# A change to a kernel

A Trainium2 kernel in raw Bass. Each change is traced through the code before it is run; then its result is given, and at the end why.

## The inputs

From the reference program:

~~~python
D_MODEL = 1024
BATCH = 1
SEQ = 256
DEPTH = 1
D_MIX = D_MODEL
D_MLSTM = D_MIX // 2
D_DIFF = D_MIX - D_MLSTM
ML_HEADS = 4
ML_HD = D_MLSTM // ML_HEADS
CONV_W = 4
CHUNK = 128
DA_HEADS = 4
DA_VD = D_DIFF // DA_HEADS
DA_QD = DA_VD // 2
Q_BLOCK = 128
REL_BUCKETS = 32
REL_MAX_DIST = 128
N_GROUPS = 4
EXP_PER_GROUP = 8
N_EXPERTS = N_GROUPS * EXP_PER_GROUP
TOP_K_FINE = 2
D_FF_EXP = 512
EPS = 1e-6
SUBLN_EPS = 1e-5
IN_COLS = 3 * D_MLSTM + 3 * D_DIFF
DEPTH_2 = 2
SSD_D_INNER = D_MODEL
SSD_HEADDIM = 64
SSD_HEADS = SSD_D_INNER // SSD_HEADDIM
SSD_GROUPS = 2
SSD_HPG = SSD_HEADS // SSD_GROUPS
SSD_STATE = 128
SSD_CONV = 4
SSD_CHUNK = 128
SSD_CONV_DIM = SSD_D_INNER + 2 * SSD_GROUPS * SSD_STATE
RET_HEADS = 4
RET_QK_DIM = 128
RET_HEAD_V = D_MODEL // RET_HEADS
RET_CHUNK = 128
ROPE_BASE = 10000.0
ATT_Q_HEADS = 16
ATT_KV_HEADS = 2
ATT_GROUP = ATT_Q_HEADS // ATT_KV_HEADS
ATT_HEAD_DIM = D_MODEL // ATT_Q_HEADS
WINDOW = 128
ATT_BLOCK = 128
N_BRANCH = 3
D_FF = 2816
def setup_inputs(seed=0):
    out = dict(first_inputs(seed))
    for name, value in second_inputs(seed + 1).items():
        if name != "x":
            out[name + "_2"] = value
    return out
def setup_inputs(seed=0):
    import zlib
    import numpy as np
    out = dict(_drawn_inputs(seed))
    spreads = {}
    factors = {'b_rg': 2.87, 'attn_sinks_2': 6.082}
    for name, (base, spread) in spreads.items():
        noise = np.random.default_rng([zlib.crc32(name.encode()), seed]).standard_normal(out[name].shape)
        drawn = base * np.exp(spread * noise) if base else spread * noise
        out[name] = __import__('jax').numpy.asarray(drawn.astype(out[name].dtype))
    for name, factor in factors.items():
        out[name] = (out[name] * factor).astype(out[name].dtype)
    return out
~~~

## The kernel

This version passes the check below. Parts that the changes do not touch are left out, as marked.

~~~python
from contextlib import ExitStack, contextmanager
import math
import concourse.bass as bass
import numpy as np
from concourse import mybir
P = 128
T = 256
TT = T // P
D = 1024
KT = D // P
UNIT = 2048
SLOTS = 6
# ... lines 13 to 21 left out
QUAD = 4
QUADS = EXPERTS // QUAD
LAM_INIT = 0.8 - 0.6 * math.exp(-0.3 * 0)
EPS = 1e-6
# ... lines 26 to 31 left out
CONV_T = 12
RET_H = 4
ATT_H = 16
ATT_D = 64
# ... lines 36 to 52 left out
FIRST = [("g2", KT), ("convw", 16), ("convb", 4), ("mnorm", 4), ("mskip", 4), ("wgate", 12 * GATE_ROWS),
         ("bi", 1), ("bf", 1), ("lam", 256), ("danorm", 1), ("wroute", KT * 36), ("broute", 36),
# ... lines 55 to 59 left out
    out, at = {}, 0
# ... lines 61 to 64 left out
def place(jobs, banks):
    where, uses = {}, [0] * banks
    for i, name in enumerate(jobs):
        if name is None:
            continue
# ... lines 70 to 74 left out
FIRST_JOBS = ([f"n1.{i}" for i in range(4)]
# ... lines 76 to 78 left out
              + ["kd.1", "gcol", "bc.0", "bc.1"]
# ... lines 80 to 83 left out
              + [f"out.{n}.{t}" for n in range(2) for t in range(2)]
              + [f"n2.{i}" for i in range(4)] + ["route", "rank"])
PROJECTIONS = [f"{s}.{i}" for s in ("c", "v", "qd", "kd", "vd", "z") for i in range(2)]
OUT_SPLIT = [f"out.{n}.{u}" for u in range(2) for n in range(2)]
FIRST_SPLIT = PROJECTIONS[1:] + OUT_SPLIT
# ... lines 89 to 99 stand in the diff
            ("d_var", 1), ("ym", 1), ("y_lo", 1), ("unit_lo", 1), ("dn", 1), ("ym", 1), ("y_lo", 1), ("unit_lo", 1), ("y_lo", 1), ("unit_lo", 1),
# ... lines 101 to 107 stand in the diff
def with_skips(jobs):
    return [n for job in jobs for n in ([None, job] if job in [f"f1.in.{i}.a" for i in SKIPPED] else [job])]
LAYER_JOBS = ([f"f1.n.{i}" for i in range(4)] + with_skips(ffn_in_jobs("f1"))
              + [f"f1.out.{n}.{t}" for n in range(2) for t in range(2)]
# ... lines 112 to 171 left out
    def bank(self, job):
        return self.where[job][0]
# ... lines 174 to 177 left out
    def full(self, job):
        return self.full_sems[self.bank(job)]
    def free(self, job):
        return self.free_sems[self.bank(job)]
    def filled(self, job):
        return self.full(job), self.count(job, 1)
    def drained(self, job):
        return self.free(job), self.count(job, 1)
    def claim(self, pe, job):
        b, use = self.where[job]
        if self.base[b] + use:
            pe.wait_ge(self.free(job), self.count(job, 0))
# ... lines 190 to 194 left out
class Units:
    def __init__(self, landed_sems, parts_sem, units, slots, base, parts_base, B, l=None):
        self.landed_sems, self.parts_sem, self.base, self.B, self.l = landed_sems, parts_sem, base, B, l
# ... lines 198 to 210 left out
    def landed(self, name):
# ... lines 212 to 227 left out
class Flags:
    def __init__(self, make, prefix, per, l=None, before={}):
        self.make, self.prefix, self.per, self.l, self.before = make, prefix, per, l, before
        self.sems, self.raised, self.asked = {}, {}, {}
    def sem(self, name):
        if name not in self.sems:
            self.sems[name] = self.make(f"{self.prefix}{name}")
        return self.sems[name]
    def __getitem__(self, name):
        self.raised[name] = self.raised.get(name, 0) + 1
        return self.sem(name)
    def at(self, name, k=1):
        self.asked[name] = max(k, self.asked.get(name, 0))
        n = k + self.before.get(name, 0)
        assert n > 0, name
        return self.sem(name), (n if self.l is None else self.l * self.per.get(name, 1) + n)
# ... lines 244 to 248 left out
class Progress:
# ... lines 250 to 256 left out
    def sem(self, name):
        if name not in self.loads:
            self.loads[name] = self.make(name)
        return self.loads[name]
# ... lines 261 to 264 left out
    def at(self, name, k=1):
        engine, counts = self.where[name]
        return self.sems[engine], counts[k - 1]
# ... lines 268 to 270 left out
class Chain:
    def __init__(self, engine, sem, base=0, per=0, l=None):
        self.engine, self.sem, self.base, self.per, self.l, self.n = engine, sem, base, per, l, 0
    def __call__(self, ins):
        self.n += 1
        n = self.base + self.n
        ins.then_inc(self.sem, 1)
        self.engine.wait_ge(self.sem, n if self.l is None else self.l * self.per + n)
def bc(ap, shape):
    while len(ap.shape) < len(shape):
        ap = ap.unsqueeze(len(ap.shape))
    return ap.to_broadcast(shape)
def split(ap, n):
    return ap.rearrange("p (n b) -> p n b", n=n)
class Memory:
    def __init__(self, area):
        self.area, self.at, self.high = area, 0, 0
    def take(self, n):
        ap = self.area[:, self.at:self.at + n]
# ... lines 290 to 297 stand in the diff
    pool.tensor_tensor(out, out, minus_half, ALU.pow).then_inc(flag, 1)
def inverse_root(pool, step, out, sums, minus_half, width, eps, flag):
    step(pool.tensor_scalar(out, sums, 1.0 / width, eps, ALU.mult, ALU.add))
    pool.tensor_tensor(out, out, minus_half, ALU.pow).then_inc(flag, 1)
def turn_rows(pe, B, names, ps, src, ident, F, f):
    for job in names:
        B.claim(pe, job)
    for t in range(TT):
        pe.wait_ge(*F.at(f"{f}.xn", t + 1))
        for i, job in enumerate(names):
# ... lines 308 to 329 stand in the diff
def project_columns(pe, B, U, ps, ring, job, unit, moving, ready=None):
    B.claim(pe, job)
    pe.wait_ge(*U.landed(unit))
    w = ring[U.slot(unit)].rearrange("p (k n) -> p k n", k=KT)
    for c in range(2):
        for k in range(KT):
            if ready and c == 0:
                pe.wait_ge(*ready[k])
            mm = pe.matmul(ps[B.bank(job)][:, c * T:(c + 1) * T], w[:, k, c * P:(c + 1) * P], moving[:, k, :],
                           start=k == 0, stop=k == KT - 1)
    mm.then_inc(B.full(job), 1)
def project_rows(pe, B, U, ps, ring, jobs, units, held):
    for u, unit in enumerate(units):
        pe.wait_ge(*U.landed(unit))
        w = ring[U.slot(unit)].rearrange("p (k n) -> p k n", k=KT // 2)
        for t in range(TT):
            if u == 0:
                B.claim(pe, jobs[t])
            for k in range(KT // 2):
                kk = u * (KT // 2) + k
                mm = pe.matmul(ps[B.bank(jobs[t])][:], held[:, kk, t * P:(t + 1) * P], w[:, k, :],
                               start=kk == 0, stop=kk == KT - 1)
# ... lines 352 to 355 left out
def expert_load(sp, m, landed, experts, u, quad):
    block = [u in units for units in BLOCKS].index(True)
    at = BLOCKS[block].index(u) * UNIT
    sp.dma_start(m.expert_slots[slot_of(u)], experts[quad, block, :, at:at + UNIT]).then_inc(landed[landing(u)], 16)
def load_units(sp, U, ring, source, ring_read=None, after_first=None, wait_too=None):
    for i, name in enumerate(U.names):
        if wait_too:
            wait_too(i)
        before = U.before(i)
        if before is not None:
            sp.wait_ge(*U.given_back(U.names[before]))
        elif U.l is not None:
            name_before = U.names[U.last(U.slots[i])]
            sp.wait_ge(*(U.given_back_by_layer_before(name_before) if U.ends[name_before] is None else ring_read))
        sp.dma_start(ring[U.slots[i]], source(i)).then_inc(U.landed_sems[U.slots[i]], 16)
# ... lines 371 to 378 stand in the diff
        earlier = [n for n in FIRST_SPLIT[:FIRST_SPLIT.index(name)] if HIGH_HOME[n] == home]
        if earlier:
            act.wait_ge(*U.given_back(earlier[-1]))
        act.wait_ge(*U.landed(name))
        act.activation(m.high[home], m.ring[U.slot(name)], ACT.Copy).then_inc(F["unit_hi"], 1)
    def evict(job, dst):
        act.wait_ge(*B.filled(job))
        act.activation(dst, split(ps[B.bank(job)][:], 2) if len(dst.shape) == 3 else ps[B.bank(job)][:],
                       ACT.Copy).then_inc(B.free(job), 1)
# ... lines 388 to 394 stand in the diff
    first_unit("v.0")
    act.wait_ge(*F.at("lam_dots", 2))
    act.activation(m.lam[:, 2:4], m.lam[:, 0:2], ACT.Exp).then_inc(F["lam_exp"], 1)
    first_unit("v.1")
# ... lines 399 to 401 left out
    act.wait_ge(*F.at("conv", 4))
    act.activation(m.cv, m.cv, ACT.Silu).then_inc(F["cact"], 1)
# ... lines 404 to 412 left out
    step(act.activation(m.frow[1][0:4, :], m.frow[1][0:4, :], ACT.Exp, scale=-1.0))
# ... lines 414 to 421 left out
    act.activation(m.em, m.gcol[:, 8:16], ACT.Exp, scale=-1.0).then_inc(F["em"], 1)
    for h in range(H1):
        act.wait_ge(*B.drained(f"bc.{h // 2}"))
# ... lines 425 to 442 left out
    def gate(i):
        job = f"z.{i}"
        act.wait_ge(*B.filled(job))
        act.activation(m.ez[:, 2 * i:2 * i + 2, :], split(ps[B.bank(job)][:], 2), ACT.Tanh, scale=0.5).then_inc(B.free(job), 1)
    def whole(c, scale):
        act.activation(m.yhi_first_r[:, c, :], m.yT[:, c, :], ACT.Copy, scale=scale).then_inc(F["y_hi"], 1)
# ... lines 449 to 456 left out
    whole(slice(0, 2), 0.5)
    gate(1)
    act.wait_ge(*F.at("ym", 2))
    whole(slice(2, 4), 0.5)
# ... lines 461 to 463 left out
    whole(slice(4, 8), 1.0)
# ... lines 465 to 469 left out
    act.activation(m.junk, m.x[:, 0, :], ACT.Square, scale=D ** -0.5, accum_out=m.ss[:, 0:1]).then_inc(F["n2.ss"], 1)
# ... lines 471 to 473 left out
    act.wait_ge(*F.at("n2.ss"))
    act.activation(m.junk, m.x[:, 1, :], ACT.Square, scale=D ** -0.5, accum_out=m.ss[:, 1:2]).then_inc(F["n2.ss"], 1)
# ... lines 476 to 481 left out
def raw_columns(copy, eng, B, ps, m, F, odd, t, flag):
    for i in range(odd, 4, 2):
        job = f"n2.{i}"
        eng.wait_ge(*(F.at("xturned", i + 1) if t == 0 else B.filled(job)))
        dst, bank = m.hT[:, 2 * i:2 * i + 2, t * P:(t + 1) * P], half_of(ps, B, job, t)
        ins = copy(dst, bank, ACT.Copy) if odd else copy(dst, bank)
# ... lines 488 to 497 stand in the diff
    inverse_root(pool, step, m.dv, m.dv, m.half[:, 0:8], P, SUBLN_EPS, F["d_rstd"])
    for t in range(TT):
        pool.wait_ge(*F.at("n2.ss", t + 1))
        root_of_mean_of(pool, step, m, m.ss, t, F["n2.rstd"])
# ... lines 502 to 509 stand in the diff
        slot = U.slot(name)
        dve.wait_ge(*F.at("unit_hi", FIRST_SPLIT.index(name) + 1))
        dve.tensor_tensor(m.ring_r[slot], m.ring[slot], m.high[HIGH_HOME[name]].bitcast(F32),
# ... lines 513 to 519 stand in the diff
    first_unit("c.1")
    dve.wait_ge(F.sem("params"), 16)
    for i in range(2):
        dve.tensor_tensor_reduce(m.lamj[:, i * 64:(i + 1) * 64], p["lam"][:, i * 128:i * 128 + 64],
                                 p["lam"][:, i * 128 + 64:i * 128 + 128], 1.0, 0.0, ALU.mult, ALU.add,
                                 m.lam[:, i:i + 1]).then_inc(F["lam_dots"], 1)
    wroute = p["wroute"].rearrange("p (k n) -> p k n", k=KT)
    dve.tensor_tensor(wroute, wroute, bc(p["g2"], [P, KT, 36]), ALU.mult).then_inc(F["wroute"], 1)
    for i in range(2):
# ... lines 529 to 532 left out
        dve.wait_ge(*F.at("pad"))
        for h in (2 * i, 2 * i + 1):
            causal_conv(dve, step, m.cv[:, h, :], m.cpad[:, h, :], p["convw"][:, 4 * h:4 * h + 4],
                        p["convb"][:, h:h + 1], F["conv"])
# ... lines 537 to 548 left out
    dve.wait_ge(*F.at("cact"))
    for h in range(H1):
        dve.tensor_scalar(m.cv[:, h, :], m.cv[:, h, :], p["mskip"][:, h:h + 1], None, ALU.mult).then_inc(F["skip"], 1)
    dve.wait_ge(*F.at("lam_exp"))
# ... lines 553 to 567 left out
        job = f"bc.{i}"
        dve.wait_ge(*B.filled(job))
        spread_and_mask(dve, split(ps[B.bank(job)][:], 2), m.me[:, 2 * i:2 * i + 2, :], m.c["mask"], B.free(job))
    scale = 64 ** -0.5
# ... lines 572 to 574 left out
        job = f"ds0.{c}"
# ... lines 576 to 581 left out
    for hp in range(2):
        for c in range(2):
            job = f"ds1.{hp}.{c}"
            dve.wait_ge(*B.filled(job))
            dst = m.dp[1][:, c, 2 * hp:2 * hp + 2, :]
# ... lines 587 to 591 left out
            dve.tensor_reduce(m.dmax[:, n:n + 2], dst, AX.X, ALU.max, negate=True).then_inc(F["ds_max"], 1)
# ... lines 593 to 616 left out
    for t in range(TT):
        job = f"num.{t}"
        dve.wait_ge(*B.filled(job))
        dve.tensor_tensor(m.hm[:, 4 * t:4 * t + 4, :], split(ps[B.bank(job)][:], 4),
                          bc(m.den[:, 4 * t:4 * t + 4], [P, 4, P]), ALU.mult).then_inc(B.free(job), 1)
# ... lines 622 to 624 left out
        job = f"daT.{i}"
# ... lines 626 to 633 left out
        job = f"hT.{i}"
# ... lines 635 to 661 left out
    dve.tensor_tensor(m.ydh, m.ydh, bc(m.dv, [P, 8, P]), ALU.mult).then_inc(F["dn"], 1)
# ... lines 663 to 665 left out
        job = f"ydT.{i}"
# ... lines 667 to 682 left out
    def normal_rows(t):
        for n in range(2):
            dve.wait_ge(*B.drained(f"out.{n}.{t}"))
        dve.wait_ge(*F.at("n2.rstd", t + 1))
        dve.tensor_scalar(m.xn[:, t, :], m.x[:, t, :], m.ss[:, t:t + 1], None, ALU.mult).then_inc(F["n2.xn"], 1)
    normal_rows(0)
    dve.wait_ge(*F.at("n2.rstd", 2))
# ... lines 690 to 692 left out
def causal_conv(dve, step, out, padded, w, b, flag):
    step(dve.tensor_scalar(out, padded[:, 0:T], w[:, 0:1], b, ALU.mult, ALU.add))
    for j in range(1, 4):
        ins = dve.scalar_tensor_tensor(out=out, in0=padded[:, j:j + T], scalar=w[:, j:j + 1], in1=out,
                                       op0=ALU.mult, op1=ALU.add)
        if j < 3:
            step(ins)
    ins.then_inc(flag, 1)
def later_taps(dve, step, out, padded, w, flag):
    for j in range(1, 4):
        ins = dve.scalar_tensor_tensor(out=out, in0=padded[:, j:j + T], scalar=w[:, j:j + 1], in1=out,
                                       op0=ALU.mult, op1=ALU.add)
        if j < 3:
            step(ins)
    ins.then_inc(flag, 1)
def spread_and_mask(dve, bank, out, mask, flag):
# ... lines 709 to 711 left out
    dve.tensor_tensor(out[:, :, T:T + P], bank[:, :, P:T], both, ALU.add).then_inc(flag, 1)
def centre(dve, step, x, stat, width, flag):
    step(dve.tensor_reduce(stat, x, AX.X, ALU.add, negate=True))
    step(dve.tensor_scalar(stat, stat, 1.0 / width, None, ALU.mult))
    dve.tensor_tensor(x, x, bc(stat, list(x.shape)), ALU.add).then_inc(flag, 1)
def first_tensor(pe, m, ps, B, U, F):
    ident = m.c["ident"]
    ring = m.ring
    pe.wait_ge(F.sem("const_in"), 16)
    turn_rows(pe, B, [f"n1.{i}" for i in range(4)], ps, m.xn, ident, F, "n1")
    def first_unit(name, k):
        pe.wait_ge(*F.at("unit_lo", FIRST_SPLIT.index(name) + 1))
# ... lines 724 to 727 left out
    def turn_tokens(name, src):
        for i in range(2):
            pe.wait_ge(*B.drained(f"{src}.{i}"))
        for t in range(TT):
            job = f"{name}.{t}"
            B.claim(pe, job)
            for h in range(H1):
                mm = pe.transpose(ps[B.bank(job)][:, h * P:(h + 1) * P], m.cols[src][:, h, t * P:(t + 1) * P], ident)
            mm.then_inc(B.full(job), 1)
    def turn_heads(name, src, ready):
        pe.wait_ge(*F.at(ready))
        for i in range(2):
            job = f"{name}.{i}"
            B.claim(pe, job)
            for k in range(2):
                for t in range(TT):
# ... lines 744 to 751 stand in the diff
    pe.wait_ge(F.sem("params"), 16)
    pe.wait_ge(*F.at("cact"))
    for name, w in (("mq", m.p["wmq"]), ("mk", m.p["wmk"])):
        for i in range(2):
# ... lines 756 to 769 left out
    for k in range(12):
        src = m.cols[("mq", "mk", "v")[k // 4]]
        mm = pe.matmul(ps[B.bank("gates")][0:GATE_ROWS, 0:T], wgate[:, k, :], src[:, k % 4, :], start=k == 0, stop=k == 11)
# ... lines 773 to 778 left out
    for half, row in enumerate((m.frow[0], m.frow[5])):
        for t in range(TT):
            o = half * 8 + t * 4
            mm = pe.transpose(ps[B.bank("gcol")][:, o:o + 4], row[0:4, t * P:(t + 1) * P], ident[0:4, 0:4])
    mm.then_inc(B.full("gcol"), 1)
    for i in range(2):
        spread_rows(pe, B, ps, f"bc.{i}", m.frow[4], ident, 4, 2 * i)
# ... lines 786 to 791 left out
    for h in range(H1):
        for c in range(2):
            half = slice(c * 64, c * 64 + 64)
# ... lines 795 to 798 left out
    for hp in range(2):
        for c in range(2):
            B.claim(pe, f"ds1.{hp}.{c}")
        for k in range(2):
            for c in range(2):
                job, half, h = f"ds1.{hp}.{c}", slice(c * 64, c * 64 + 64), 2 * hp + k
# ... lines 805 to 817 left out
        job = f"num.{t}"
# ... lines 819 to 833 left out
    for i in range(3):
        job = f"daT.{i}"
        B.claim(pe, job)
        pe.wait_ge(*F.at("da", 1 if i == 0 else 2))
        for k in range(4):
            src = m.dp[0][:, 0, k, :] if i == 0 else m.dp[1][:, 0, 2 * (i - 1) + k // 2, (k % 2) * P:(k % 2 + 1) * P]
# ... lines 840 to 848 left out
        job = f"dout.{t}"
# ... lines 850 to 866 left out
    def out_part(n, t, u, ks):
        parts = first_unit(f"out.{n}.{u}", KT // 2)
        for k in ks:
            kk = u * (KT // 2) + k
# ... lines 871 to 873 left out
    for half in range(2):
# ... lines 875 to 894 left out
    wroute = m.p["wroute"].rearrange("p (k n) -> p k n", k=KT)
# ... lines 896 to 916 left out
    bank = ps[B.bank(job)]
# ... lines 918 to 922 left out
        mm = pe.matmul(ps[B.bank(job)][:, k * T:(k + 1) * T], ident[0:n, first + k:first + k + 1].to_broadcast([n, P]),
                       rows[0:n, :], start=True, stop=True)
# ... lines 925 to 932 left out
    bank, chosen, before, ones = ps[B.bank("rank")], m.r.chosen, m.c["before"], m.c["ones"][:, 0:P]
# ... lines 934 to 949 left out
        ins = dve.scalar_tensor_tensor(out=r.lg[:, t, :], in0=ps[B.bank("route")][:, t * 36:(t + 1) * 36],
                                       scalar=m.ss[:, t:t + 1], in1=m.p["broute"], op0=ALU.mult, op1=ALU.add)
# ... lines 952 to 956 left out
    full = [P, TT, GROUPS, PER_GROUP]
# ... lines 958 to 963 left out
    step(dve.scalar_tensor_tensor(out=r.le, in0=r.hot1, scalar=NEG, in1=r.le, op0=ALU.mult, op1=ALU.add))
# ... lines 965 to 974 left out
    bank = ps[B.bank("rank")]
    step(dve.scalar_tensor_tensor(out=r.rank, in0=bank[:, 0:64].rearrange("p (t e) -> p t e", t=TT), scalar=1.0,
                                  in1=r.chosen, op0=ALU.add, op1=ALU.mult))
# ... lines 978 to 981 left out
        ins = dve.tensor_tensor(r.ranks[:, t, EXPERTS:PASSES * EXPERTS].rearrange("p (q e) -> p q e", q=PASSES - 1),
                                r.rank[:, t, :].unsqueeze(1).to_broadcast([P, PASSES - 1, EXPERTS]),
                                bc(m.c["first"][:, 1:], [P, PASSES - 1, EXPERTS]), ALU.subtract)
# ... lines 985 to 1005 left out
        ins = dve.tensor_copy(r.gates[:, t, EXPERTS:].rearrange("p (q e) -> p q e", q=PASSES - 1),
                              r.gates[:, t, 0:EXPERTS].unsqueeze(1).to_broadcast([P, PASSES - 1, EXPERTS]))
# ... lines 1008 to 1037 left out
def moe_select(dve, m, out, turn):
    at = turn * QUAD
    cols = m.r.ranks[:, :, bass.ds(at, QUAD)]
    o = out.rearrange("p t (e s) -> p t e s", e=QUAD)
    for t in range(TT):
        ins = dve.tensor_tensor(o[:, t], m.c["slot"].rearrange("p (e s) -> p e s", e=QUAD),
                                bc(cols[:, t, :], [P, QUAD, CAP]), ALU.is_equal)
# ... lines 1045 to 1098 left out
def moe_gather(pe, m, ps, M):
    for g in range(2):
        for k in range(4):
            kk = 4 * g + k
# ... lines 1103 to 1106 left out
def moe_tensor(pe, m, ps, F, M, landed):
    ident = m.c["ident"]
# ... lines 1109 to 1119 left out
    with pe.Fori(0, turns) as i:
        pe.wait_ge(M["hidden"], since(i))
        for first, bank in ((0, GATE), (UP_UNIT, UP)):
# ... lines 1123 to 1144 left out
        def sums(n):
# ... lines 1146 to 1220 left out
def unit_hi(act, m, U, F, names, j, his):
# ... lines 1222 to 1225 left out
def unit_lo(dve, m, U, F, f, names, j, his):
# ... lines 1227 to 1233 left out
def split_columns(pe, B, ps, job, parts, moving, ready=None):
    for c in range(2):
        mm = column_half(pe, B, ps, job, parts, moving, c, ready)
    mm.then_inc(B.full(job), 1)
def column_half(pe, B, ps, job, parts, moving, c, ready=None):
# ... lines 1239 to 1248 left out
    for c, job in enumerate(jobs):
        B.claim(pe, job)
        bank = ps[B.bank(job)]
# ... lines 1252 to 1258 left out
def whole_half(pe, B, U, ps, m, job, unit, t, ready=None, between=None):
# ... lines 1260 to 1283 left out
        job = f"{f}.n.{i}"
# ... lines 1285 to 1290 left out
def turned(B, F, f, i, t):
    return F.at("turned", TURNED_BEFORE[f] + i + 1) if t == 0 else B.filled(f"{f}.n.{i}")
def half_of(ps, B, job, t):
    return split(ps[B.bank(job)][:], 2)[:, :, t * P:(t + 1) * P]
# ... lines 1295 to 1311 left out
        job = f"{f}.out.{n}.{t}"
# ... lines 1313 to 1323 left out
        for kk in (2 * i, 2 * i + 1):
# ... lines 1325 to 1368 left out
def ffn_columns_scalar(act, m, ps, B, F, f, gain, t):
    for i in (1, 3):
        job = f"{f}.n.{i}"
        act.wait_ge(*turned(B, F, f, i, t))
        bank = half_of(ps, B, job, t)
        for k in range(2):
            kk = 2 * i + k
            ins = act.activation(m.hfull[:, kk, t * P:(t + 1) * P], bank[:, k, :], ACT.Copy, scale=gain[:, kk:kk + 1])
        ins.then_inc(F["whole_act"] if t == 0 else B.free(job), 1)
def ffn_parts_scalar(act, m, B, F, f):
    for t in range(TT):
        tokens = slice(t * P, (t + 1) * P)
# ... lines 1381 to 1392 left out
        job = f"{f}.out.{n}.{t}"
# ... lines 1394 to 1402 left out
def ffn_vector(dve, step, m, ps, B, U, F, f, gain, post, next_unit, next_columns, post_landed=None):
# ... lines 1404 to 1437 left out
        job, c = f"{f}.n.{i}", slice(2 * i, 2 * i + 2)
# ... lines 1439 to 1441 left out
def ffn_parts_vector(dve, m, F, f):
    for t in range(TT):
        tokens = slice(t * P, (t + 1) * P)
# ... lines 1445 to 1452 left out
        job = f"{f}.out.{n}.{t}"
# ... lines 1454 to 1468 left out
def root_of_mean_of(pool, step, m, out, t, flag):
    step(pool.tensor_tensor(out[:, t:t + 1], out[:, t:t + 1], m.c["eps"][:, 0:1], ALU.add))
    pool.tensor_tensor(out[:, t:t + 1], out[:, t:t + 1], m.half[:, 0:1], ALU.pow).then_inc(flag, 1)
# ... lines 1472 to 1492 left out
def mix_tensor(pe, m, ps, B, U, F):
    ident, ring = m.c["ident"], m.ring
    moving = [x.rearrange("p t k n -> p k t n") for x in (m.mh_r, m.mhlo_r)]
    def part_rows(job, parts, u, t, held, ready=None, between=None):
        for k in range(KT // 2):
            kk = u * (KT // 2) + k
# ... lines 1499 to 1547 left out
        job = f"xbc.{i}"
# ... lines 1549 to 1568 left out
    def mid_columns(job, held, ready=None):
# ... lines 1570 to 1581 left out
    for half, row in enumerate((m.drow[0], m.drow[1])):
# ... lines 1583 to 1591 left out
        job = f"xst.{i}"
# ... lines 1593 to 1624 left out
        job = f"sy.{i}"
# ... lines 1626 to 1654 left out
        job = f"rT.{i}"
# ... lines 1656 to 1664 left out
        mm = pe.transpose(ps[B.bank("avT")][:, t * P:(t + 1) * P], m.akv[:, T + t * P:T + (t + 1) * P], ident)
# ... lines 1666 to 1668 left out
    def scores(t, groups):
        per, keys = (4, P) if t == 0 else (2, T)
        for g in groups:
            for kv in range(2):
                B.claim(pe, f"as.{t}.{kv}.{g}")
            for k in range(per):
                for kv in range(2):
                    job, half = f"as.{t}.{kv}.{g}", slice(kv * 64, kv * 64 + 64)
# ... lines 1677 to 1703 left out
        job = f"{name}.{b}.{i}"
# ... lines 1705 to 1745 left out
def mix_columns_scalar(act, m, ps, B, F, t):
    for i in range(4):
        act.wait_ge(*turned(B, F, "mx", i, t))
        bank = half_of(ps, B, f"mx.n.{i}", t)
        for k in range(2):
            kk = 2 * i + k
            ins = act.activation(m.mh_r[:, t, kk, :], bank[:, k, :], ACT.Copy, scale=m.lp["gmix"][:, kk:kk + 1])
        ins.then_inc(F["mx.hi"], 1)
def mix_scalar(act, step, m, ps, B, U, F, next_unit, next_columns):
# ... lines 1755 to 1779 left out
    for i in range(6):
        job = f"xbc.{i}"
# ... lines 1782 to 1789 left out
        for n in (2 * i, 2 * i + 1):
            ins = act.activation(m.xc[:, n, :], m.xpad[:, n, 0:T], ACT.Identity, bias=lp["convb"][:, n:n + 1],
                                 scale=lp["convw"][:, 4 * n:4 * n + 1])
# ... lines 1793 to 1809 left out
        job = f"z.{i}"
# ... lines 1811 to 1816 left out
        job = f"cb.{g}"
# ... lines 1818 to 1831 left out
    act.activation(m.omean, m.ov, ACT.Copy, scale=-1.0 / T).then_inc(F["o_mean"], 1)
    step(act.activation(m.oshift, m.ov, ACT.Copy, scale=-T ** -1.5))
    for n in range(TT * RET_H):
        ins = act.activation(m.osqh[:, n, :], m.roh[:, n, :], ACT.Square, scale=T ** -0.5, bias=m.oshift[:, n:n + 1],
                             accum_out=m.ov[:, n:n + 1])
# ... lines 1837 to 1845 left out
    def queries(i):
        job = f"aq.{i}"
        act.wait_ge(*B.filled(job))
        act.activation(m.aq[:, 2 * i:2 * i + 2, :], split(ps[B.bank(job)][:], 2), ACT.Copy,
                       scale=ATT_D ** -0.5).then_inc(B.free(job), 1)
# ... lines 1851 to 1859 left out
        ins = act.activation(m.rgh[:, n, :], m.rgh[:, n, :], ACT.Copy, scale=m.ov[:, n:n + 1])
# ... lines 1861 to 1873 left out
        job = f"g.{b}.{i}"
# ... lines 1875 to 1886 left out
    for i in range(4):
        job = f"rT.{i}"
        act.wait_ge(*B.filled(job))
        for k in range(2):
            n = 2 * i + k
            ins = act.activation(m.yret[:, n, :], ps[B.bank(job)][:, k * T:(k + 1) * T], ACT.Copy,
                                 scale=lp["gret"][:, n:n + 1])
# ... lines 1894 to 1899 left out
        ins = act.activation(m.yhi_r[1][:, k, :], m.zT[:, k, :], ACT.Copy, scale=lp["gssd"][:, k:k + 1])
# ... lines 1901 to 1923 left out
    act.activation(m.srs, m.srs, ACT.Exp, scale=-0.5).then_inc(F["ssd_rs"], 1)
# ... lines 1925 to 1960 left out
    at = 2 * ((i + 2) % 4)
    return m.sg[:, at:at + 2, :]
def turned_probs(eng, m, ps, B, F, t, kv, j, s):
    job = f"ap.0.{kv}.{j}" if t == 0 else f"ap.1.{kv}.{j}.{s}"
# ... lines 1965 to 1969 left out
    dst = m.pT[:, n * 512:(n + 1) * 512]
# ... lines 1971 to 1977 left out
def mix_columns_vector(dve, step, m, ps, B, F, t):
    for i in range(4):
        job = f"mx.n.{i}"
        dve.wait_ge(*F.at("mx.hi", 4 * t + i + 1))
        bank = half_of(ps, B, job, t)
        for k in range(2):
            kk = 2 * i + k
# ... lines 1985 to 2042 left out
    for at in (32, 64, 96):
# ... lines 2044 to 2047 left out
        job = f"rs.{h}"
# ... lines 2049 to 2058 left out
        job, t, g = f"xst.{i}", i // 2, i % 2
# ... lines 2060 to 2064 left out
        job = f"sbc.{i}"
# ... lines 2066 to 2076 left out
        job = f"sy.{i}"
# ... lines 2078 to 2109 left out
        ins = dve.scalar_tensor_tensor(out=m.roh[:, n, :], in0=m.roh[:, n, :], scalar=m.omean[:, n:n + 1],
                                       in1=m.rgh[:, n, :], op0=ALU.add, op1=ALU.mult)
# ... lines 2112 to 2249 left out
def lay_out(sb, both):
# ... lines 2251 to 2264 left out
    with both(F32) as sb_f32:
        m.xn = split(sb_f32("rows", TT * D), TT)
        hT, ring, area = sb_f32("columns", KT * T), sb_f32("ring", SLOTS * UNIT), sb_f32("work", total)
# ... lines 2268 to 2285 left out
    W = Memory(area)
# ... lines 2287 to 2360 left out
    W = Memory(area)
# ... lines 2362 to 2369 left out
    W = Memory(area)
# ... lines 2371 to 2392 left out
    conv = W.take(CONV_T * (T + 3) + CONV_T * T)
# ... lines 2394 to 2406 left out
    turned = W.take(KT * T)
# ... lines 2408 to 2417 left out
def build(nc, x, const, first, second, layer, post, post2, normf, w_first, w_experts, w_layers, out):
    with ExitStack() as ctx:
        def sb(name, shape, dt):
            return ctx.enter_context(nc.sbuf_tensor(name, shape, dt))
        def sem(name):
            return ctx.enter_context(nc.semaphore(name))
# ... lines 2424 to 2429 left out
        full = [sem(f"bank{b}_full") for b in range(BANKS)]
        free = [sem(f"bank{b}_read") for b in range(BANKS)]
        landed = [sem(f"slot{s}_landed") for s in range(SLOTS)]
        parts = sem("unit_parts_read")
        F = Progress(sem, FIRST_ORDER)
        B1 = Banks(full, free, FIRST_JOBS, [0] * BANKS)
        U1 = Units(landed, parts, FIRST_UNITS, FIRST_SLOTS, [0] * SLOTS, LAYER_PARTS, B1)
        M = {n: sem(f"moe_{n}") for n in ("sel", "selg", "gathered", "columns", "used", "gate_silu", "dve_step", "hidden",
                                          "turned", "selgT", "hid_turned", "hidT", "rows", "summed", "added")}
        gained = sem("gained_rows")
        flags = {}
        first_layer = Flags(lambda n: flags[n] if n in flags else flags.setdefault(n, sem(n)), "b_", {})
        steps = {n: sem(f"{n}_step") for n in ("pool", "act", "dve")}
        layer_loads, table_loads, post_loads, post2_loads = [sem(n) for n in ("layer_loads", "table_loads", "post_loads",
                                                                              "post2_loads")]
        experts_landed = [sem(f"expert_slot{u}_landed") for u in range(EXPERT_SLOTS)]
        def layer_parts(l):
            B = Banks(full, free, LAYER_JOBS, B1.after(), l)
            U = Units(landed, parts, LAYER_UNITS, LAYER_SLOTS, *U1.after(), B, l)
            G = Flags(lambda n: flags[n] if n in flags else flags.setdefault(n, sem(n)), "b_", LAYER_PER, l, LAYER_BEFORE)
            return B, U, G
        raised = [{} for _ in range(LAYERS)]
        def close(G):
            for n, k in G.raised.items():
                raised[G.l][n] = raised[G.l].get(n, 0) + k
# ... lines 2455 to 2461 stand in the diff
                    expert_load(sp, m, experts_landed, w_experts, first_in(slot), 0)
            load_units(sp, U1, m.ring, lambda i: w_first[i],
                       after_first={2: lambda: sp.dma_start(m.first_area, first).then_inc(F.sem("params"), 16),
                                    SLOTS - 1: fill_free})
            turns = moe_loads(sp, m, B1, U1, F, M, experts_landed, w_experts)
            sp.wait_ge(M["used"], turns * LOADS + 2)
            sp.sem_inc(F.sem("const_in"), 1)
            def last_experts(i):
                if i == min(SECOND_IN.values()):
                    sp.wait_ge(M["used"], turns * LOADS + max(SECOND_IN) + 1)
            for l in range(LAYERS):
                B, U, G = layer_parts(l)
                load_units(sp, U, m.ring, lambda i: w_layers[l, i], G.at("f2.pss", 0), None, last_experts if l == 0 else None)
                close(G)
# ... lines 2476 to 2482 stand in the diff
            first_pool(pool, first, m, B1, F)
            pool.wait_ge(*F.at("passes"))
            pool.dma_start(m.normf, normf.to_broadcast([P, D])).then_inc(table_loads, 16)
            pool.dma_start(m.layer_area, layer[0]).then_inc(layer_loads, 16)
            for t in range(TT):
                root, mean = m.ss[:, t:t + 1], m.pr[:, t:t + 1]
                pool.wait_ge(*first_layer.at("f2.pss", t + 1))
                root_of_mean_of(pool, first, m, m.ss, t, first_layer["f2.prstd"])
                pool.wait_ge(*first_layer.at("f2.prstd", t + 1))
                pool.wait_ge(*first_layer.at("f2.ss", t + 1))
                for _ in range(2):
                    first(pool.tensor_tensor(mean, mean, root, ALU.mult))
                root_of_mean_of(pool, first, m, m.pr, t, first_layer["f2.rstd"])
# ... lines 2496 to 2512 left out
        def _(act):
# ... lines 2514 to 2517 left out
            for t in range(TT):
                act.wait_ge(M["added"], turns * 4 + 2 + t)
                act.activation(m.spare[t], m.x[:, t, :], ACT.Square, scale=D ** -0.5,
                               accum_out=m.ss[:, t:t + 1]).then_inc(first_layer["f2.pss"], 1)
                act.wait_ge(*first_layer.at("f2.pss", t + 1))
                act.wait_ge(gained, t + 1)
                act.activation(m.spare[t], m.xn[:, t, :], ACT.Square, scale=D ** -0.5,
                               accum_out=m.pr[:, t:t + 1]).then_inc(first_layer["f2.ss"], 1)
# ... lines 2526 to 2550 left out
        def _(dve):
# ... lines 2552 to 2556 left out
            for t in range(TT):
                dve.wait_ge(M["added"], turns * 4 + 2 + t)
                dve.tensor_tensor(m.xn[:, t, :], m.x[:, t, :], m.normf, ALU.mult).then_inc(gained, 1)
# ... lines 2560 to 2567 left out
            for t in range(TT):
                dve.wait_ge(gained, t + 1)
                dve.wait_ge(*first_layer.at("f2.prstd", t + 1))
                dve.tensor_scalar(m.x[:, t, :], m.xn[:, t, :], m.ss[:, t:t + 1], None, ALU.mult).then_inc(first_layer["f2.x"], 1)
                dve.wait_ge(*first_layer.at("f2.x", t + 1))
                dve.wait_ge(*first_layer.at("f2.rstd", t + 1))
                dve.tensor_scalar(m.xn[:, t, :], m.x[:, t, :], m.pr[:, t:t + 1], None,
                                  ALU.mult).then_inc(first_layer["f2.xn"], 1)
# ... lines 2576 to 2618 left out
def cols(v):
# ... lines 2620 to 2641 left out
def kernel(**inputs):
# ... lines 2643 to 2647 left out
    ident = np.eye(P, dtype=np.float32)
# ... lines 2649 to 2732 left out
~~~

## The check

Each version is built for the chip and then run in the instruction-level simulator with its race detector on. The run must end, and the outputs must be finite and agree with the reference within bounds. A version can fail by a data race, a semaphore race, a deadlock, NaN or inf, wrong values, a read of memory that it has not written, or a refusal by the build. The simulator fills memory that was never written with NaN and refuses most reads of bytes that still belong to an earlier tile.

## Change 1, to the kernel above

~~~diff
--- before.py
+++ after.py
@@ -89,11 +89,11 @@
 FIRST_UNITS = ([(name, name) for name in PROJECTIONS] + [(name, name if name.endswith(".1") else None) for name in OUT_SPLIT])
 HIGH_HOME = dict(zip(FIRST_SPLIT, "MDLMDLMLMPLMPRM"))
 FIRST_ORDER = {
-    "act": [("n1.ss", 2), ("x_hi", 1), ("unit_hi", 2), ("lam_exp", 1), ("unit_hi", 3), ("cact", 1),
+    "act": [("n1.ss", 2), ("n1.cols_act", 2), ("x_hi", 1), ("unit_hi", 2), ("lam_exp", 1), ("unit_hi", 3), ("cact", 1),
             ("unit_hi", 2), ("softplus", 1), ("unit_hi", 2), ("em", 1), ("me", 8), ("ds_exp", 16),
             ("unit_hi", 3), ("h_sq", 1), ("d_sq", 1), ("unit_hi", 1), ("y_hi", 2),
             ("unit_hi", 1), ("y_hi", 1), ("unit_hi", 1), ("n2.ss", 1), ("xcols_act", 2), ("n2.ss", 1), ("lg_exp", 2), ("le_exp", 1)],
-    "dve": [("pad", 1), ("n1.xn", 2), ("x_lo", 1), ("unit_lo", 1), ("lam_dots", 2), ("wroute", 1), ("unit_lo", 1), ("conv", 2),
+    "dve": [("pad", 1), ("n1.xn", 2), ("n1.cols", 2), ("x_lo", 1), ("unit_lo", 1), ("lam_dots", 2), ("wroute", 1), ("unit_lo", 1), ("conv", 2),
             ("unit_lo", 1), ("conv", 2), ("unit_lo", 4),
             ("irow", 1), ("absf", 1), ("minf", 1), ("skip", 4), ("rows", 2), ("unit_lo", 1),
             ("ds_max", 6), ("unit_lo", 1), ("da", 2), ("unit_lo", 2), ("h_centred", 1), ("h_var", 1), ("hn", 1), ("unit_lo", 1),
@@ -101,7 +101,7 @@
             ("xcols", 2), ("n2.xn", 1),
             ("lg_max", 1), ("chosen", 1), ("n2.xn", 1), ("le_diff", 1), ("passes", 1)],
     "pool": [("n1.rstd", 2), ("h_rstd", 1), ("d_rstd", 1), ("n2.rstd", 2)],
-    "pe": [("xturned", 4)]}
+    "pe": [("n1.turned", 4), ("xturned", 4)]}
 def ffn_in_jobs(f):
     return [f"{f}.in.{i}" for i in range(WHOLE_UNITS)] + [f"{f}.in.{i}.{n}" for i in range(WHOLE_UNITS, FT) for n in "ab"]
 SKIPPED = range(4, 18, 2)
@@ -290,8 +290,9 @@
         self.at += n
         self.high = max(self.high, self.at)
         return ap
-def square_sums(act, x, scratch, sums, flag):
-    for t in range(TT):
+def square_sums(act, x, scratch, sums, landed, flag):
+    for t in range(TT):
+        act.wait_ge(landed, (t + 1) * 16)
         act.activation(scratch[:, t, :], x[:, t, :], ACT.Square, scale=D ** -0.5, accum_out=sums[:, t:t + 1]).then_inc(flag(), 1)
 def root_of_mean(pool, step, out, eps, minus_half, flag):
     step(pool.tensor_tensor(out, out, eps, ALU.add))
@@ -308,22 +309,23 @@
             for k in range(2):
                 mm = pe.transpose(ps[B.bank(job)][:, k * T + t * P:k * T + t * P + P],
                                   src[:, t, (2 * i + k) * P:(2 * i + k + 1) * P], ident)
-            if t == TT - 1:
-                mm.then_inc(B.full(job), 1)
-def take_columns(eng, B, names, ps, dst, gain, odd):
-    for i, job in enumerate(names):
-        if i % 2 != odd:
-            continue
-        eng.wait_ge(*B.filled(job))
-        bank = split(ps[B.bank(job)][:], 2)
-        if not odd:
-            eng.tensor_tensor(dst[:, 2 * i:2 * i + 2, :], bank, bc(gain[:, 2 * i:2 * i + 2], [P, 2, T]),
-                              ALU.mult).then_inc(B.free(job), 1)
-        else:
-            for k in range(2):
-                ins = eng.activation(dst[:, 2 * i + k, :], bank[:, k, :], ACT.Copy,
-                                     scale=gain[:, 2 * i + k:2 * i + k + 1])
-            ins.then_inc(B.free(job), 1)
+            mm.then_inc(F[f"{f}.turned"] if t == 0 else B.full(job), 1)
+def take_columns(eng, B, F, f, names, ps, dst, gain, odd, flag):
+    for t in range(TT):
+        tokens = slice(t * P, (t + 1) * P)
+        for i, job in enumerate(names):
+            if i % 2 != odd:
+                continue
+            eng.wait_ge(*(F.at(f"{f}.turned", i + 1) if t == 0 else B.filled(job)))
+            bank = half_of(ps, B, job, t)
+            if not odd:
+                ins = eng.tensor_tensor(dst[:, 2 * i:2 * i + 2, tokens], bank, bc(gain[:, 2 * i:2 * i + 2], [P, 2, P]),
+                                        ALU.mult)
+            else:
+                for k in range(2):
+                    ins = eng.activation(dst[:, 2 * i + k, tokens], bank[:, k, :], ACT.Copy,
+                                         scale=gain[:, 2 * i + k:2 * i + k + 1])
+            ins.then_inc(F[flag] if t == 0 else B.free(job), 1)
 def wait_columns(pe, B, names):
     for job in names:
         pe.wait_ge(*B.drained(job))
@@ -371,8 +373,7 @@
         if after_first is not None and i in after_first:
             after_first[i]()
 def first_scalar(act, step, m, ps, B, U, F):
-    act.wait_ge(F.sem("x_in"), 16)
-    square_sums(act, m.x, m.xn, m.ss, lambda: F["n1.ss"])
+    square_sums(act, m.x, m.xn, m.ss, F.sem("x_in"), lambda: F["n1.ss"])
     act.wait_ge(F.sem("const_in"), 16)
     def first_unit(name):
         home = HIGH_HOME[name]
@@ -388,7 +389,7 @@
     def columns(name, i):
         evict(f"{name}.{i}", m.cols[name][:, 2 * i:2 * i + 2, :])
     n1 = [f"n1.{i}" for i in range(4)]
-    take_columns(act, B, n1, ps, m.xT, m.c["g1"], 1)
+    take_columns(act, B, F, "n1", n1, ps, m.xT, m.c["g1"], 1, "n1.cols_act")
     wait_columns(act, B, n1)
     act.activation(m.hT_r, m.xT, ACT.Copy).then_inc(F["x_hi"], 1)
     first_unit("c.1")
@@ -488,10 +489,10 @@
         ins.then_inc(F[flag] if flag else B.free(job), 1)
 def first_pool(pool, step, m, B, F):
     step(pool.memset(m.half, -0.5))
+    for t in range(TT):
+        pool.wait_ge(*F.at("n1.ss", t + 1))
+        inverse_root(pool, step, m.ss[:, t:t + 1], m.ss[:, t:t + 1], m.half[:, 0:1], 1, EPS, F["n1.rstd"])
     pool.wait_ge(F.sem("const_in"), 16)
-    for t in range(TT):
-        pool.wait_ge(*F.at("n1.ss", t + 1))
-        root_of_mean_of(pool, step, m, m.ss, t, F["n1.rstd"])
     pool.wait_ge(*F.at("h_var"))
     inverse_root(pool, step, m.hv, m.hv, m.half[:, 0:8], P, EPS, F["h_rstd"])
     pool.wait_ge(*F.at("d_var"))
@@ -502,8 +503,8 @@
 def first_vector(dve, step, m, ps, B, U, F, M):
     p = m.p
     dve.memset(m.cpad[:, :, 0:3], 0.0).then_inc(F["pad"], 1)
-    dve.wait_ge(F.sem("x_in"), 16)
-    for t in range(TT):
+    for t in range(TT):
+        dve.wait_ge(F.sem("x_in"), (t + 1) * 16)
         dve.wait_ge(*F.at("n1.rstd", t + 1))
         dve.tensor_scalar(m.xn[:, t, :], m.x[:, t, :], m.ss[:, t:t + 1], None, ALU.mult).then_inc(F["n1.xn"], 1)
     def first_unit(name):
@@ -513,7 +514,7 @@
                           ALU.subtract).then_inc(F["unit_lo"], 1)
     dve.wait_ge(F.sem("const_in"), 16)
     n1 = [f"n1.{i}" for i in range(4)]
-    take_columns(dve, B, n1, ps, m.xT, m.c["g1"], 0)
+    take_columns(dve, B, F, "n1", n1, ps, m.xT, m.c["g1"], 0, "n1.cols")
     wait_columns(dve, B, n1)
     dve.wait_ge(*F.at("x_hi"))
     dve.tensor_tensor(m.xlo_first_r, m.xT, m.hT_r.bitcast(F32), ALU.subtract).then_inc(F["x_lo"], 1)
@@ -744,8 +745,7 @@
                     mm = pe.transpose(ps[B.bank(job)][:, k * T + t * P:k * T + t * P + P],
                                       src[:, t * 4 + 2 * i + k, :], ident)
             mm.then_inc(B.full(job), 1)
-    wait_columns(pe, B, [f"n1.{i}" for i in range(4)])
-    project_columns(pe, B, U, ps, ring, "c.0", "c.0", m.xT)
+    project_columns(pe, B, U, ps, ring, "c.0", "c.0", m.xT, [B.drained(f"n1.{k // 2}") for k in range(KT)])
     pe.wait_ge(*F.at("x_lo"))
     for job in ("c.1", "v.0", "v.1", "qd.0"):
         project(job)
@@ -2455,7 +2455,8 @@
         block = ctx.enter_context(nc.Block())
         @block.sync
         def _(sp):
-            sp.dma_start(m.x, x.rearrange("b (t p) d -> p (b t) d", p=P)).then_inc(F.sem("x_in"), 16)
+            for t in range(TT):
+                sp.dma_start(m.x[:, t, :], x[0, t * P:(t + 1) * P, :]).then_inc(F.sem("x_in"), 16)
             sp.dma_start(m.const[:], const).then_inc(F.sem("const_in"), 16)
             def fill_free():
                 for slot in (18, 19):
@@ -2476,7 +2477,7 @@
             G = layer_parts(LAYERS - 1)[2]
             sp.wait_ge(*G.at("f2.x", 2))
             sp.dma_start(out.rearrange("b (t p) d -> p (b t) d", p=P), m.x).then_inc(F.sem("x_in"), 16)
-            sp.wait_ge(F.sem("x_in"), 32)
+            sp.wait_ge(F.sem("x_in"), (TT + 1) * 16)
         @block.gpsimd
         def _(pool):
             first = Chain(pool, steps["pool"])
~~~

### Trace

1. The hunks in order.
- FIRST_ORDER: "act" gains ("n1.cols_act", 2), "dve" gains ("n1.cols", 2), "pe" gains ("n1.turned", 4).
- `square_sums`: takes `landed` and waits for (t+1)*16 before each token half.
- `turn_rows`: at t=0 each job raises "n1.turned"; at t=1 it raises the bank's full semaphore.
- `take_columns`: reads each bank in two token halves; t=0 raises `flag`, t=1 raises the bank's free semaphore.
- `first_scalar`: the single x_in wait goes, and x_in is passed down.
- `first_pool`: `root_of_mean_of` becomes `inverse_root` with width 1 and an immediate EPS; the const_in wait moves below it.
- `first_vector`: the x_in wait is now (t+1)*16 inside the loop.
- `first_tensor`: `wait_columns` is dropped; c.0 waits per k through `ready`.
- sync: the x load becomes two DMAs on x_in; the closing wait becomes (TT+1)*16 = 48.

2. Counts against FIRST_ORDER. With odd=1, ACT visits i=1 and i=3. At t=0 that raises "n1.cols_act" twice, and at t=1 it raises the free semaphores of n1.1 and n1.3 once each. DVE with odd=0 visits i=0 and i=2, so "n1.cols" is raised twice. PE raises "n1.turned" four times. The places fit too: n1.cols_act falls between n1.ss and x_hi, n1.cols between n1.xn and x_lo, and n1.turned before xturned. The counts agree.

3. Shapes. `half_of(ps, B, job, t)` splits 512 columns into 2x256 and takes t*128 to t*128+128, giving [128, 2, 128]. The destination `dst[:, 2i:2i+2, tokens]` is the same, and the gain broadcasts to [P, 2, P]. The transposes write k*256+t*128 for 128 columns, so the half read is the half written. For t=0 and i=3 the reader waits for n1.turned 4, raised by the fourth job. Closed.

4. Pool arithmetic. `inverse_root(..., m.half[:, 0:1], 1, EPS, ...)` gives ss*1.0 + 1e-6, then the power -0.5. ss already holds the mean, because Square has scale D**-0.5 and so squares to x*x/1024. `m.half` was filled under `step`, which waits. The new form no longer reads `m.c["eps"]`, so the const_in wait can follow it; the n2 call that does read eps still comes after that wait. The operands are [P,1] in SBUF, with immediates. Closed.

5. PE and c.0. The list has eight entries, n1.0, n1.0, n1.1, n1.1, up to n1.3, used at c=0. k=0 needs columns 0 and 1 of xT, both written by i=0. The drained wait is raised by the t=1 operation; the t=0 write of the same columns was issued earlier on the same engine, and the Trainium skill's PSUM page calls the ScalarE and VectorE queues strict FIFO. At c=1 all eight waits have already passed. xT is complete for each k. Later PE work also lies behind these waits. Does x_hi still wait for all columns? `wait_columns(act, B, n1)` stays, and DVE's remains as well.

6. The banks between t=0 and t=1. Can PE write a bank while another engine reads it? DVE issues both n1.xn operations before `take_columns`, so n1.xn can be 2 when the t=0 transposes finish. In `turn_rows`, t=1 waits only for `F.at(f"{f}.xn", t + 1)` and then transposes into bank n1.0 at columns 128 to 255 and 384 to 511. DVE's t=0 read of that bank, columns 0 to 127 and 256 to 383, starts from n1.turned 1. No printed line makes PE wait for n1.cols or n1.cols_act before t=1. The bytes are disjoint, but bank and quadrants are the same, and the Trainium skill's PSUM page states that such a TensorE write beside a VectorE read collides even at disjoint columns. Before the change, the reader waited for the full semaphore, raised after t=1. This is an open hazard; whether it is reported depends on the checker's treatment of same-bank accesses. For banks n1.1 and n1.3 the same holds with ACT.

7. The x loads. SP issues, back to back:
`sp.dma_start(m.x[:, t, :], x[0, t * P:(t + 1) * P, :]).then_inc(F.sem("x_in"), 16)` for t=0 and t=1. No wait stands between them. Both are in flight, and x_in goes from 0 to 32 in total. The slices themselves are right: rows 0 to 127 to m.x[:, 0, :], rows 128 to 255 to m.x[:, 1, :], which equals the old rearrangement.

8. What does `act.wait_ge(landed, 16)` at t=0 prove? Each DMA's 16 is made of completions of separate engines. If ten engines have finished their share of load 0 and six that of load 1, x_in is 16 while parts of m.x[:, 0, :] are still missing. The Trainium skill's DMA page states exactly this: two DMAs in flight on one semaphore can satisfy the wait for the first early, and completion is not FIFO per issuing engine. Even taken as whole increments of 16, load 1 may finish first and meet the wait meant for load 0. ACT would then square half 0 unlanded.

9. Does another line close it? At t=0 ACT has no earlier wait; its first instruction is this one. DVE's wait for 16 has the same defect, although its n1.rstd 1 wait follows ACT's square; that chain itself hangs on the ambiguous 16. At t=1 the wait for 32 is sound, since both loads total 32. For some other loads the kernel gives separate semaphores: `slot{s}_landed` per ring slot, and layer_loads and table_loads apart. Nothing here closes the wait for 16.

10. The end of the kernel. The output DMA raises x_in from 32 to 48, and `sp.wait_ge(F.sem("x_in"), (TT + 1) * 16)` is 48. The output follows f2.x, long after both loads. Sound.

11. Deadlock. PE t=0 needs n1.xn 1, which needs n1.rstd 1, n1.ss 1 and x_in. The readers need n1.turned, raised without any reader's help. No cycle is seen.

12. Weighing. Two faults stand: the wait for 16 on x_in, which either load's increments can meet, and the unordered same-bank access of step 6. The first sits on the very first wait of ACT and does not depend on how banks are checked. The second comes later. The forecast is a semaphore race on x_in.

Verdict before the run: it fails with a semaphore race (chance of passing: 8 in 100).

### Result

The version failed with a semaphore race.

~~~text
SemaphoreRace: Activation (I-985) waits for semaphore $172 x_in >= 16, which can be met by SP (I-52) (incremented it to 16) and also by SP (I-53) (incremented it to 32): on hardware the wait may pass after either.
~~~

## Trying a fix

Step 8 found this fault. SP (I-52) and SP (I-53) are the two x loads, both incrementing x_in; Activation (I-985) is the first `act.wait_ge(landed, ...)`, for 16. Each load needs its own semaphore, which mends the same wait in `first_vector` too.

~~~diff
--- before.py
+++ after.py
@@ -293,5 +293,5 @@
 def square_sums(act, x, scratch, sums, landed, flag):
     for t in range(TT):
-        act.wait_ge(landed, (t + 1) * 16)
+        act.wait_ge(landed[t], 16)
         act.activation(scratch[:, t, :], x[:, t, :], ACT.Square, scale=D ** -0.5, accum_out=sums[:, t:t + 1]).then_inc(flag(), 1)
 def root_of_mean(pool, step, out, eps, minus_half, flag):
@@ -374,5 +374,5 @@
             after_first[i]()
 def first_scalar(act, step, m, ps, B, U, F):
-    square_sums(act, m.x, m.xn, m.ss, F.sem("x_in"), lambda: F["n1.ss"])
+    square_sums(act, m.x, m.xn, m.ss, [F.sem("x_in"), F.sem("x_late")], lambda: F["n1.ss"])
     act.wait_ge(F.sem("const_in"), 16)
     def first_unit(name):
@@ -505,5 +505,5 @@
     dve.memset(m.cpad[:, :, 0:3], 0.0).then_inc(F["pad"], 1)
     for t in range(TT):
-        dve.wait_ge(F.sem("x_in"), (t + 1) * 16)
+        dve.wait_ge(F.sem(("x_in", "x_late")[t]), 16)
         dve.wait_ge(*F.at("n1.rstd", t + 1))
         dve.tensor_scalar(m.xn[:, t, :], m.x[:, t, :], m.ss[:, t:t + 1], None, ALU.mult).then_inc(F["n1.xn"], 1)
@@ -2457,5 +2457,5 @@
         def _(sp):
             for t in range(TT):
-                sp.dma_start(m.x[:, t, :], x[0, t * P:(t + 1) * P, :]).then_inc(F.sem("x_in"), 16)
+                sp.dma_start(m.x[:, t, :], x[0, t * P:(t + 1) * P, :]).then_inc(F.sem(("x_in", "x_late")[t]), 16)
             sp.dma_start(m.const[:], const).then_inc(F.sem("const_in"), 16)
             def fill_free():
@@ -2478,5 +2478,5 @@
             sp.wait_ge(*G.at("f2.x", 2))
             sp.dma_start(out.rearrange("b (t p) d -> p (b t) d", p=P), m.x).then_inc(F.sem("x_in"), 16)
-            sp.wait_ge(F.sem("x_in"), (TT + 1) * 16)
+            sp.wait_ge(F.sem("x_in"), 32)
         @block.gpsimd
         def _(pool):
~~~

Each 16 now comes from one load only, so either order of landing is safe. x_in receives 16 from half 0 and 16 from the output, hence the closing 32. The patch takes one more semaphore, and the total in use rests partly on left-out lines. The same-bank overlap of step 6 remains and may be reported next; its bytes are disjoint, so a check that goes by bytes would pass it. Chance of passing: 74 in 100.

The patched version failed with a data race.

~~~text
PsumBankConflict: PSUM bank conflict (core 0): PE WRITE(bank0) and the earlier DVE READ(bank0) both use PSUM bank 0, partitions 0-31, and nothing orders them: the earlier instruction is DVE instruction #4 and engine PE is only synchronized with DVE instructions through #3. Two engines may not access one 2048-byte PSUM bank within the same 32-partition quadrant at the same time, reads included and whether or not their bytes overlap (here partitions 0-127 on DVE and 0-127 on PE): the bank is one single-ported RAM per partition and the hardware does not arbitrate. On trn2 the NEFF runs to completion and NRT reports TRAINIUM_NC_ERROR_TYPE_PSUM_COLLISION (NRT_EXEC_COMPLETED_WITH_ERR, code 1004), a colliding read can return corrupted data and a colliding Activation or DVE write is mostly dropped; measured for every pairing of a PE write, an Activation read or write and a DVE read or write in one block, clean across quadrants and across banks. Order the two with a semaphore wait, or put them on different banks. (neuron-cc's scheduler fences such pairs, in a pass concourse does not run; Tile
~~~

### A second try, on top of the first

The x_in race is gone; the hazard of step 6, which it hid, now shows. DVE instruction #4 is the first `n1.cols` operation: `pad` is 1, the two `n1.xn` are 2 and 3. It reads bank 0, likely that of n1.0, after `n1.turned` 1. PE's second pass in `turn_rows` waits only for `n1.xn` 2, hence "through #3", and then writes that bank. The halved reads of `take_columns` set this off; ACT has the same gap on n1.1 and n1.3. The repair has to make PE wait, before each job's second transposes, for that job's first half to be read: `n1.cols` 1 and 2 for jobs 0 and 2, `n1.cols_act` 1 and 2 for jobs 1 and 3. The flags exist already, so the wait belongs in `turn_rows`, job by job.

~~~diff
--- before.py
+++ after.py
@@ -307,4 +307,6 @@
         pe.wait_ge(*F.at(f"{f}.xn", t + 1))
         for i, job in enumerate(names):
+            if t > 0:
+                pe.wait_ge(*F.at(f"{f}.cols_act" if i % 2 else f"{f}.cols", i // 2 + 1))
             for k in range(2):
                 mm = pe.transpose(ps[B.bank(job)][:, k * T + t * P:k * T + t * P + P],
~~~

Each of the four banks is now written again only after its first half has been read, and the second read still waits for the full semaphore. The first reads need only first-pass transposes, const_in and earlier work, so no cycle forms. The count is i // 2 + 1, at most the 2 listed in FIRST_ORDER. The remaining risk is a fault later in the kernel that both races hid. Chance of passing: 88 in 100.

The patched version passed the check.

The run confirms the two patches together, in the simulator and not on a chip. The patch cures both faults: each load has its own count, and each bank is written again only after its first half is read. "Each of the four banks" rests on left-out placement. The half reads of `raw_columns` show no such PE wait in printed lines; the run gives no reason to mend them.

## Why change 1 failed

The Trainium skill's DMA page gives the first rule: with two DMAs in flight on one semaphore, a wait for the first can pass early, so each in-flight slot needs its own. Before the change a single load brought x_in to 16, and the output DMA came only after the `f2.x` wait.

The second rule is in its PSUM page: two engines may not use one bank and quadrant at the same time, even at disjoint columns. Before the change, readers waited for the full semaphore, raised after PE's last transpose into the bank.

A chip could be harmed by the first fault too: the DMA page records stale partitions read on trn2 from this pattern. This kernel was not run on a chip.

The trace in hindsight. The forecast of the first failure was right. Steps 7 to 9 decided it.

Step 6 was right as well: once the loads had separate semaphores, the check reported its overlap between PE and DVE, so the question it left open about the checker is answered. Its counterpart on ACT was never reported by itself, and the patched version orders both.

Step 5 has a slip: "k=0 needs columns 0 and 1 of xT". `moving[:, k, :]` takes index 0 alone at k=0; job n1.0 covers k=0 and k=1, so the conclusion holds. That step also infers completion of the t=0 write from a FIFO queue. In the patched version PE waits for the t=0 operations of n1.0 and n1.2 directly, so the inference is no longer needed there.

To carry over. When one DMA is split into several that are in flight together, check every wait below their combined total on a shared semaphore: on it only the total proves that any particular piece landed, so for an earlier use give that piece a semaphore of its own. When reads of a PSUM bank are split as well, the writer must be ordered after each early read before it touches the same bank and quadrant again.
